# A change to a kernel

A Trainium2 kernel in raw Bass. Each change is traced through the code before it is run; then its result is given, and at the end why.

## The inputs

From the reference program:

~~~python
D_MODEL = 1024
BATCH = 1
SEQ = 256
DEPTH = 2
N_MEM = 256
EPS = 1e-6
A_WIDTH = 512
CONV_WIDTH = 3
POOL_WINDOWS = (2, 4, 8, 16)
POOL_GROUP = 128
B_WIDTH = 512
C_HEADS = 8
C_LATENT = 128
C_HEAD_DIM = 64
IDX_HEADS = 8
IDX_DIM = 64
DSA_TOPK_MAX = 256
Q_BLOCK = 128
REL_BUCKETS = 32
REL_MAX_DIST = 128
D_HEADS = 4
D_KEY = 128
D_VAL = 128
CHUNK = 64
X_HEADS = 4
X_HEAD_DIM = 256
N_KEYS = 128
N_EXPERTS = 16384
PEER_HEADS = 8
PEER_QDIM = 256
PEER_HALF = 128
PEER_TOPK = 16
PEER_BLOCK = 128
EVEN_SPLITS = (512, 512, 512, 512)
ODD_SPLITS = (1024, 128, 512, 64, 8, 512, 512, 512, 512)
EVEN_IN = 2048
ODD_IN = 3784
MIX_WIDTH = 1024
BLOCK = 128
MLA_HEADS = 8
MLA_Q_LORA = 256
MLA_KV_LORA = 128
MLA_NOPE = 64
MLA_ROPE = 32
MLA_V = 64
ROPE_BASE = 10000.0
DIL_HEADS = 8
DIL_HEAD_DIM = 64
DIL_PATTERNS = ((128, 1), (512, 4), (2048, 16))
SWA_Q_HEADS = 16
SWA_KV_HEADS = 2
SWA_HEAD_DIM = 64
SWA_WINDOW = 128
D_FF = -(-8 * D_MODEL // (3 * 256)) * 256
N_ODD = DEPTH // 2
def setup_inputs(seed=0):
    out = dict(first_inputs(seed))
    for name, value in second_inputs(seed + 1).items():
        if name != "x":
            out[name + "_2"] = value
    return out
def setup_inputs(seed=0):
    import zlib
    import numpy as np
    out = dict(_drawn_inputs(seed))
    spreads = {}
    factors = {'even_pool_scale': 2.901,
     'odd_kv_norm': 8.0,
     'odd_hg_norm': 6.684,
     'mem_norm': 5.988,
     'xattn_norm': 7.456,
     'peer_norm': 4.487,
     'e_q_norm_2': 7.498,
     'e_kv_norm_2': 4.002,
     'ffn_norm_2': 2.745,
     'o_sinks_2': 3.558}
    for name, (base, spread) in spreads.items():
        noise = np.random.default_rng([zlib.crc32(name.encode()), seed]).standard_normal(out[name].shape)
        drawn = base * np.exp(spread * noise) if base else spread * noise
        out[name] = __import__('jax').numpy.asarray(drawn.astype(out[name].dtype))
    for name, factor in factors.items():
        out[name] = (out[name] * factor).astype(out[name].dtype)
    return out
~~~

## The kernel

This version passes the check below. Parts that the changes do not touch are left out, as marked.

~~~python
from contextlib import ExitStack
import concourse.bass as bass
from concourse import mybir
import numpy as np
P = 128
T = 256
NT = T // P
D = 1024
DC = D // P
EPS = 1e-6
BLK = 1024
SLOTS = 2
NBUF = 4
BANKS = 4
ALL_BANKS = 8
# ... lines 16 to 18 left out
NEG = -1.0e30
# ... lines 20 to 23 left out
D_FF = 2816
FC = D_FF // P
# ... lines 26 to 43 left out
NORMS = [("mix0", DC, "mix_norm", 0), ("mem", DC, "mem_norm", 0), ("x0", DC, "xattn_norm", 0),
# ... lines 45 to 48 left out
NORM_NO = {n[0]: i for i, n in enumerate(NORMS)}
# ... lines 50 to 52 left out
        "mix2": "e_out", "ffn0": "ffn0d", "mix3": "o_out", "ffn1": "ffn1d"}
def attention_items(kind):
    heads = {"x0": 4, "x1": 4, "dsa": 8, "mla": 16, "swa": 16}[kind]
    return [(h, tt) for h in range(heads) for tt in range(NT)]
# ... lines 57 to 65 stand in the diff
    def g(key, reader):
        groups.append((key, reader))
    def lin(name, n, reader, per=1):
        for m in range(n):
            g((name, m), reader)
            for b in range(per):
                blocks.append(((name, m, b), (name, m)))
# ... lines 73 to 84 left out
        for tt in range(NT):
# ... lines 86 to 88 left out
    def keys_values(l):
        x = f"x{l}"
        lin(x + "k", 8, "act")
        if l == 0:
            norm(x)
        for hh in range(2):
# ... lines 95 to 101 stand in the diff
            keys_values(0)
        else:
            norm(x)
        lin(x + "q", 8, "act")
        att(x, "act")
        lin(x + "o", 8, "dve")
# ... lines 108 to 115 stand in the diff
            for tt in range(NT):
                for f in range(2):
                    g((p + "s", tt, b, f), "act")
        if l == 0:
            keys_values(1)
        for tt in range(NT):
# ... lines 122 to 160 left out
    for tt in range(NT):
        g(("iw", tt), "dve")
    levels(2, 4)
    for kp in range(4):
# ... lines 165 to 194 left out
    for m in range(13):
        g(("mla_in", m), "act")
        blocks.append((("mla_in", m, 0), ("mla_in", m)))
        if m == 6:
            g(("cq_sq",), "act")
        if m == 8:
            g(("ckv2_sq",), "act")
# ... lines 202 to 208 stand in the diff
            for s in range(2):
                g(("uq", h, s), "dve")
    blocks.append((("uk",), ("uk", 7)))
    for h in range(8):
        g(("uk", h), "act")
    blocks.append((("va",), ("va", NT - 1)))
    for tt in range(NT):
# ... lines 216 to 233 left out
    for tt in range(NT):
# ... lines 235 to 242 left out
def build_stacks(nc, x, mem, vecs, cst, w_stream, iw_w, sinks, rel_bias, c_cnt, c_neg, c_masks, c_bucket,
                 c_rope, c_dil, c_swa, out):
    groups, blocks = plan_groups()
    NO = {key: n for n, (key, _) in enumerate(groups)}
# ... lines 247 to 250 left out
    seen, rank = {"act": 0, "dve": 0}, []
# ... lines 252 to 254 left out
    bank_of, before, holder, turn = [], [], {}, 0
    for n, (key, _) in enumerate(groups):
# ... lines 257 to 263 left out
    with ExitStack() as ctx:
        def sb(name, shape, dt=F32):
            return ctx.enter_context(nc.sbuf_tensor(name, shape, dt))
        def sem(name):
            return ctx.enter_context(nc.semaphore(name))
        def stage(*wanted):
            with ExitStack() as scope:
                held = [scope.enter_context(nc.sbuf_tensor(name, [P] + list(shape), dt)) for name, shape, dt in wanted]
                return [t[tuple([slice(None)] * (len(w[1]) + 1))] for t, w in zip(held, wanted)]
        AR = 32768 - DC * T
# ... lines 274 to 276 left out
        MEM0, ATT0 = AR - 2 * DC * T, AR - 2 * DC * T - 9344
        _, memH, memL = stage(("mem_before", [MEM0], F32), ("memH", [DC, T], F32R), ("memL", [DC, T], F32R))
        _, att_L, att_P, att_PT, att_O, att_OTH, att_OTL = stage(
# ... lines 280 to 291 left out
        _, rel_bucket, rel_rows = stage(("rel_before", [MEM0 - 1024], F32), ("rel_bucket", [512], F32),
# ... lines 293 to 311 left out
                ("hg_KL0", [1024], F32), ("hg_KL1", [1024], F32), ("hg_dq", [512], F32), ("hg_dk", [512], F32),
                ("hg_dq1", [512], F32), ("hg_dk1", [512], F32),
                ("hg_mask", [8, 128], F32), ("hg_S", [8, 128], F32), ("hg_X", [4, 128], F32))
# ... lines 315 to 329 stand in the diff
        sb("arena", [P, 32768])
        (sq,) = stage(("sq", [DC, T], F32))
        (onehot,) = stage(("onehot", [16, P], F32))
        act_in, wgtH, wgtL = stage(("act_in", [4, T], F32), ("wgtH", [2, T], F32R), ("wgtL", [2, T], F32R))
# ... lines 334 to 351 left out
        relb_dram = nc.dram_tensor("relb_rows", [P, 8, 512], F32, kind="Internal").ap()
# ... lines 353 to 356 left out
        FULL = slice(None)
        hn, memn, pr_q, wgt = (hnH, hnL), (memH, memL), (pr_qH, pr_qL), (wgtH, wgtL)
# ... lines 359 to 366 left out
        group_done = sem("group_done")
        read_by = {"act": sem("read_by_act"), "dve": sem("read_by_dve")}
        bank_high = sem("bank_high")
        slot_in = [sem(f"slot_in{i}") for i in range(SLOTS)]
        w_high, w_low = sem("w_high"), sem("w_low")
        v_done = sem("v_done")
        values, highs = sem("values"), sem("highs")
        sq_done, hn_done, gathered = sem("sq_done"), sem("hn_done"), sem("squares_gathered")
        chain_v, chain_a = sem("chain_v"), sem("chain_a")
        x_in, mem_in, con_in, cst_in, cnt_in, odd_in_s, rb_in, ml_in, sw_in = [
            sem(n) for n in ("x_in", "mem_in", "tables_in", "small_weights_in", "cnt_in", "odd_consts_in", "relb_in", "mla_consts_in",
                             "swa_bias_in")]
        h_parked, h_back_in, kv_back_in = [sem(n) for n in ("h_parked", "h_back_in", "x1_kv_back_in")]
        kv_parked = [sem(f"x1_kv_parked{i}") for i in range(2)]
        zero_done, ev_y, pooled = sem("zero_done"), sem("ev_y"), sem("pooled")
        att_logits, att_probs = sem("att_logits"), sem("att_probs")
        tops, exps, picks = sem("tops"), sem("exps"), sem("picks")
        onehots, weighted, wgt_high, wgt_low = [sem(n) for n in ("onehots", "weighted", "wgt_high", "wgt_low")]
        u_done, u_read, g_done, g_read = [sem(n) for n in ("u_done", "u_read", "g_done", "g_read")]
        act_parked = [sem(f"act_parked{i}") for i in range(2)]
        act_back = [sem(f"act_back{i}") for i in range(4)]
        act_sums, dve_sums = sem("act_sums"), sem("dve_sums")
        bucket_in, table_out, rows_out = [sem(n) for n in ("bucket_in", "rel_table_out", "relb_rows_out")]
        lb_max, lb_exp = sem("lb_max"), sem("lb_exp")
        hg_sig, hg_ln, hg_diff, hg_exp, hg_prod = [sem(n) for n in ("hg_sig", "hg_ln", "hg_diff", "hg_exp", "hg_prod")]
# ... lines 392 to 404 stand in the diff
                return NO[(f"ffn{key[1]}d", key[2])] - 0.5
            return NO[(f"peer{key[1]}slotT", NT - 1)] if key[0] == "peer" else NO[key]
        def split_high(eng, b, i=0):
            eng.wait_ge(slot_in[b // 2 % SLOTS], i * 16 + 16 * (b // 4 + 1))
            if b >= NBUF:
                key = freed_by(b - NBUF)
                if key[0] == "act":
# ... lines 412 to 417 stand in the diff
                    eng.wait_ge(group_done, NO[key] + 1)
            eng.activation(wH[:, b % NBUF, :], raw(b), ACT.Copy).then_inc(w_high, 1)
        pools = [range(BNO[(f"peer{l}q", 8, 0)], BNO[(f"peer{l}u", 0)] + POOLED) for l in range(2)]
        def split_low(eng, b, i=0):
            if isinstance(i, int) and any(b in (r.start, r.stop) for r in pools):
                eng.wait_ge(w_low, b)
            eng.wait_ge(w_high, i * 4 + (b + 1))
# ... lines 425 to 438 left out
        def read_of(eng, key):
            n = NO[key]
            feed(eng, n)
            eng.wait_ge(read_by[reader[n]], rank[n])
        def filled(eng, key):
            feed(eng, NO[key])
            eng.wait_ge(group_done, NO[key] + 1)
# ... lines 446 to 466 left out
        def probs_done(eng, kind, j):
            if kind in ("x0", "x1"):
                read_of(eng, (kind, "S", j))
            else:
                feed(eng, NO[(kind, "S", j)])
                eng.wait_ge(att_probs, probs_base[kind] + j + 1)
        def added(eng, name, c=DC - 1):
# ... lines 474 to 479 left out
        def _(sp):
# ... lines 481 to 492 left out
            for c in range(0, DC, 2):
                sp.wait_ge(hn_done, DC * NORM_NO["final2"] + c + 2)
                sp.dma_start(out[:, c:c + 2, :], sq[:, c:c + 2, :]).then_inc(out_done, 16)
            sp.wait_ge(out_done, 16 * DC // 2)
        @block.gpsimd
        def _(pool):
            pool.dma_start(mem_raw, mem).then_inc(mem_in, 16)
            pool.dma_start(rel_bucket[0:32], c_bucket).then_inc(bucket_in, 16)
            for dst, src in ((iww[:, :, :], iw_w), (snk[:, :], sinks),
                             (rb[:, :], rel_bias)):
                pool.dma_start(dst, src).then_inc(cst_in, 16)
# ... lines 504 to 507 left out
            def park(l):
                pool.wait_ge(read_by["dve"], rank[NO[(f"x{l}o", DC - 1)]])
# ... lines 510 to 534 left out
            pool.wait_ge(group_done, NO[("x0q", 7)] + 1)
# ... lines 536 to 547 left out
            pool.wait_ge(group_done, NO[("iw", NT - 1)] + 1)
            pool.wait_ge(rows_out, 16)
            for tt in range(NT):
                src = bass.AP(tensor=relb_dram.tensor, offset=T - 1 - tt * P, ap=[[8 * 512 - 1, P], [512, 8], [1, T]])
                pool.dma_start(od_relb[:, tt * 8:(tt + 1) * 8, :], src).then_inc(rb_in, 16)
            pool.wait_ge(group_done, NO[("dsa", "OT", NT - 1, 1)] + 1)
            for buf in kv_parked:
                pool.wait_ge(buf, 16 * 6)
            pool.dma_start(x_k, x1k_dram).then_inc(kv_back_in, 16)
# ... lines 557 to 567 stand in the diff
                if i >= DEEP:
                    probs_done(pool, "swa", i - DEEP)
                span = att_span("swa", tt)
                pool.tensor_copy(att_L[:, i % DEEP, span:span + 1], snk[:, hd:hd + 1]).then_inc(sink_set, 1)
        @block.tensor
        def _(pe):
            at = [0]
            stands = [0]
            def bank(key):
                n = NO[key]
                assert n == at[0], (key, n, at[0])
                at[0] += 1
                reused(n)
                return psum[bank_of[n]]
            def reused(n):
                if before[n] is not None:
                    pe.wait_ge(read_by[reader[before[n]]], rank[before[n]])
            def w(key):
                b = BNO[key]
                if b >= stands[0]:
                    stands[0] = b + 1
                    pe.wait_ge(w_low, b + 1)
                return wH[:, b % NBUF, :], wL[:, b % NBUF, :]
# ... lines 591 to 597 left out
            def both(pair, *ix):
                return pair[0][ix], pair[1][ix]
            def norm(name, parts, ready, base):
                ps = bank(name)
                for c, part in enumerate(parts):
                    pe.wait_ge(ready, base + c + 1)
                    last = pe.matmul(ps[:, 0:T], ones, part, start=(c == 0), stop=(c == len(parts) - 1))
                last.then_inc(group_done, 1)
            def rms(name):
                i = NORM_NO[name]
                if name in GATHERED:
                    ps = bank(("norm", name))
                    pe.wait_ge(gathered, GATHERS * (GATHERED.index(name) + 1))
                    pe.matmul(ps[:, 0:T], ones, sq[:, 0, :], start=True, stop=False)
                    pe.wait_ge(sq_done, DC * i + DC)
                    pe.matmul(ps[:, 0:T], ones, sq[:, DC - 1, :], start=False, stop=True).then_inc(group_done, 1)
                    return
# ... lines 615 to 621 stand in the diff
                held = [bank((name, m)) for m in lead]
                for k in parts if lead else []:
                    for m, ps in zip(lead, held):
                        blk = w((name, m, 0))
                        if m == lead[0]:
                            first(k)
                        last = product(ps[0:width, 0:T], both(blk, FULL, slice(k * width, (k + 1) * width)),
                                       both(src, FULL, k), k == parts[0], k == parts[-1])
                        if k == parts[-1]:
                            last.then_inc(group_done, 1)
                for m in ms[len(lead):]:
# ... lines 633 to 652 stand in the diff
                pe.wait_ge(w_low, b + 1)
                for _ in range(turns):
                    pe.matmul(psum[bank_of[n]][:, :], wH[:, b % NBUF, 0:P], wH[:, b % NBUF, 0:512], start=True, stop=True)
            def attention(kind, q_of, k_of, v_of):
# ... lines 657 to 659 left out
                def turn_outputs(half, j):
                    read_of(pe, (kind, "O", j))
                    for tt in range(NT):
# ... lines 663 to 666 left out
                        last.then_inc(group_done, 1)
                for i in range(len(items) + ATT_LAG_O):
                    if i < len(items):
# ... lines 670 to 676 left out
                        last.then_inc(group_done, 1)
# ... lines 678 to 682 left out
                    if 0 <= j < len(items):
# ... lines 684 to 688 left out
                        last.then_inc(group_done, 1)
                    j = i - ATT_LAG_O
                    if 0 <= j < len(items):
# ... lines 692 to 698 left out
                        last.then_inc(group_done, 1)
# ... lines 700 to 709 left out
            def cross(l):
# ... lines 711 to 721 left out
                attention(x, lambda hd: [x_q[:, 2 * hd + c, :] for c in range(2)],
                          lambda hd: [x_k[:, 2 * hd + c, :] for c in range(2)],
                          lambda hd, s: x_v[:, s, hd * 256:(hd + 1) * 256])
                lin(x + "o", range(8), (att_OTH, att_OTL), first=turned(x))
            def peer(l):
# ... lines 727 to 733 stand in the diff
                            ps = bank((p + "s", tt, b, f))
                            for j in range(4):
                                hp = 4 * f + j
                                last = product(ps[:, j * P:(j + 1) * P],
                                               both(pr_q, FULL, 8 * b + hp, slice(tt * P, (tt + 1) * P)),
                                               both(w((p + "key", b)), FULL, slice(hp * P, (hp + 1) * P)), True, True)
                            last.then_inc(group_done, 1)
# ... lines 741 to 744 left out
                held = [max(n for n in range(n0) if bank_of[n] == b) for b in range(ALL_BANKS)]
                def evacuated(b):
                    pe.wait_ge(read_by[reader[held[b]]], rank[held[b]])
                def acts(i, c):
                    if isinstance(i, int) and 4 * i + c < BANKS:
                        evacuated(c)
                    else:
                        pe.wait_ge(u_read, i * 4 + (l * N_KEYS + c + 1 - BANKS))
                    pe.wait_ge(w_low, i * 4 + (b0 + c + 1))
                    blk = both((wH, wL), FULL, (b0 + c) % NBUF)
                    for k in range(DC):
                        last = product(psum[c % BANKS][:, 0:T], both(blk, FULL, slice(k * P, (k + 1) * P)),
                                       both(hn, FULL, k), k == 0, k == DC - 1)
                    last.then_inc(u_done, 1)
# ... lines 759 to 769 left out
                def outs(i, c):
# ... lines 771 to 773 left out
                    for tt in range(NT):
                        for half in range(2):
                            last = product(psacc[2 * tt + half][:, :],
                                           both(wgt, FULL, c % 2, slice(tt * P, (tt + 1) * P)),
                                           both(blk, FULL, slice(half * 512, (half + 1) * 512)),
                                           isinstance(i, int) and (i, c) == (0, 0), False)
# ... lines 780 to 794 stand in the diff
                with pe.Fori(1, T // 16) as i:
                    for j in range(4):
                        acts(i, AHEAD + j)
                        tokens(i, j)
                with pe.Fori(0, (N_KEYS - AHEAD - T // 4) // 4) as i:
# ... lines 800 to 808 left out
                for half in range(2):
                    for by in (act_sums, dve_sums):
                        pe.wait_ge(by, 2 * l + half + 1)
                    for c in range(4 * half, 4 * half + 4):
# ... lines 813 to 815 left out
                        last.then_inc(group_done, 1)
            def ffn(l):
# ... lines 818 to 820 left out
                held = [bank((f + "gu", m, s)) for m, s in pairs[0:LEAD]]
                for k in range(DC):
                    for (m, s), ps in zip(pairs, held):
# ... lines 824 to 828 left out
                        if k == DC - 1:
                            last.then_inc(group_done, 1)
                for m, s in pairs[LEAD:]:
                    ps = bank((f + "gu", m, s))
                    blk = w((f + "gu", m, s))
                    for k in range(DC):
# ... lines 835 to 842 stand in the diff
            pe.wait_ge(cst_in, 48)
            pe.wait_ge(bucket_in, 16)
            pe.matmul(ps[0:8, :], rb[:, :], rel_bucket[0:32], start=True, stop=True).then_inc(group_done, 1)
            lin("even_in", range(8), hn, first=lambda k: normed("mix0", k))
            rms("mem")
            lin("even_in", range(8, 16), hn)
            for j in range(4):
                ps = bank(("pool", j))
                pe.wait_ge(pooled, j + 1)
                product(ps[:, 0:T], both(w(("pool",)), FULL, slice(j * P, (j + 1) * P)),
                        both((poolH, poolL), FULL, j), True, True).then_inc(group_done, 1)
# ... lines 854 to 858 left out
            def level(*lvs):
                for lv in lvs:
# ... lines 861 to 864 left out
                    for half in range(2):
# ... lines 866 to 870 left out
                        last.then_inc(group_done, 1)
            def scores(tt):
                for hd in range(8):
                    r = slice(64 * (hd % 2), 64 * (hd % 2) + 64)
                    ps = bank(("is", tt, hd))
                    pe.matmul(ps[:, 0:T], od_iq[r, hd // 2, tt * P:(tt + 1) * P], od_ik[r, :],
                              start=True, stop=True).then_inc(group_done, 1)
# ... lines 878 to 887 left out
            last.then_inc(group_done, 1)
# ... lines 889 to 892 left out
            for tt in range(NT):
# ... lines 894 to 898 left out
                last.then_inc(group_done, 1)
# ... lines 900 to 915 left out
            last.then_inc(group_done, 1)
# ... lines 917 to 924 left out
            for hd in range(4):
# ... lines 926 to 929 left out
                pe.matmul(ps[:, P:T], od_hi[:, 1, c], hg_S[:, hd * 2 + 1, :], start=False,
                          stop=True).then_inc(group_done, 1)
# ... lines 932 to 938 left out
            for j in range(4):
# ... lines 940 to 946 left out
                last.then_inc(group_done, 1)
            pe.wait_ge(hg_y, 4)
            lin("odd_out", range(8), (od_yH, od_yL), first=lambda k: read_of(pe, ("yc", k)) if k < 4 else None,
                parts=(4, 5, 6, 7, 0, 1, 2, 3))
# ... lines 951 to 964 left out
            for b in range(4):
                for e in range(2):
                    for s in range(2):
# ... lines 968 to 973 left out
                        last.then_inc(group_done, 1)
            for hd in range(8):
                ps = bank(("uk", hd))
                product(ps[0:96, 0:T], both(w(("uk",)), FULL, slice(hd * 96, (hd + 1) * 96)),
                        both((ml_nH, ml_nL), FULL, 2), True, True).then_inc(group_done, 1)
            for tt in range(NT):
                ps = bank(("va", tt))
                product(ps[:, :], both((ml_nH, ml_nL), FULL, 2, slice(tt * P, (tt + 1) * P)),
                        both(w(("va",)), FULL, slice(0, 512)), True, True).then_inc(group_done, 1)
# ... lines 983 to 992 stand in the diff
            rms("mix3")
            lin("swa_in", range(9), hn, first=lambda k: normed("mix3", k))
# ... lines 995 to 1002 stand in the diff
            rms("final2")
            assert at[0] == len(groups)
        @block.scalar
        def _(act):
# ... lines 1007 to 1012 left out
            def take(key):
                assert reader[NO[key]] == "act" and rank[NO[key]] == reads[0] + 1, key
                reads[0] += 1
                return filled(act, key)
            def root(key, n, dst=root_sb):
                if key[0] == "norm" and key[1] not in ("mem", "x0"):
                    assert rank[NO[key]] == reads[0] + 1, key
                    reads[0] += 1
                    act.wait_ge(group_done, NO[key] + 1)
# ... lines 1022 to 1024 left out
                act.activation(dst, ps[:, 0:T], ACT.Sqrt, bias=eps,
                               scale=1.0 / n).then_inc(read_by["act"], 1)
            def high(dst, src, key=None):
# ... lines 1028 to 1032 left out
                act.activation(dst, src, ACT.Copy).then_inc(highs, 1)
            def high_of(key, dst, scale=1.0, src=lambda ps: ps[:, 0:T]):
                ps = filled(act, key)
                act.activation(dst, src(ps), ACT.Copy, scale=scale).then_inc(bank_high, 1)
            def squares(name):
                i = NORM_NO[name]
                src = mem_raw if name == "mem" else h
                act.activation(small[:, 81:82], eps, ACT.Sqrt)
                for c in range(DC):
# ... lines 1042 to 1053 left out
                    act.activation(sq[:, c, :], src[:, c, :], ACT.Square).then_inc(sq_done, 1)
                root(("norm", name), D)
                if name not in ("final", "final2"):
                    for c in range(DC):
                        high((memH if name == "mem" else hnH)[:, c, :], sq[:, c, :])
                        if c == 1:
                            feed(act, NO[("norm", name)] + 1)
# ... lines 1061 to 1066 stand in the diff
                def halves_of(half):
                    for tt in range(NT):
                        high_of((kind, "OT", tt, half), att_OTH[:, half * 4:half * 4 + 4, tt * P:(tt + 1) * P],
                                src=lambda ps: ps[:, :].rearrange("p (a b) -> p a b", a=4))
                act.activation(small[:, 82:83], eps, ACT.Exp)
                for i in range(len(items) + ATT_LAG_O):
                    if i < len(items):
                        hd, tt = items[i]
                        span = att_span(kind, tt)
                        b = base + i
                        if kind in ("x0", "x1"):
                            ps = take((kind, "S", i))
                        feed(act, NO[(kind, "S", i)])
                        if kind in ("mla", "swa"):
                            read_of(act, (kind, "S", i))
                        else:
                            act.wait_ge(att_logits, b + 1)
                        if i >= DEEP:
                            act.wait_ge(group_done, NO[(kind, "PT", i - DEEP)] + 1)
                        if i >= 8:
                            read_of(act, (kind, "O", i - 8))
                        nmax, total = small[:, i % 8:i % 8 + 1], small[:, 8 + i % 8:9 + i % 8]
                        if kind in ("x0", "x1"):
                            act.activation(att_P[:, i % DEEP, 0:span], ps[:, 0:span], ACT.Exp, bias=nmax,
                                           accum_out=total).then_inc(read_by["act"], 1)
                        else:
                            ext = span + (1 if kind == "swa" else 0)
                            if kind == "swa":
                                act.wait_ge(sink_set, i + 1)
                            act.activation(att_P[:, i % DEEP, 0:ext], att_L[:, i % DEEP, 0:ext], ACT.Exp, bias=nmax,
                                           scale=-1.0, accum_out=total).then_inc(att_probs, 1)
                    j = i - ATT_LAG_PT
                    if 0 <= j < len(items):
                        hd, tt = items[j]
                        span = att_span(kind, tt)
                        ps = take((kind, "PT", j))
                        if j >= DEEP:
                            act.wait_ge(group_done, NO[(kind, "O", j - DEEP)] + 1)
                        act.activation(att_PT[:, j % DEEP, 0:span], ps[:, 0:span], ACT.Copy).then_inc(read_by["act"], 1)
                    if i - ATT_LAG_OT == len(items) // 2 - 1:
                        halves_of(0)
                halves_of(1)
            def cross(l):
# ... lines 1110 to 1119 left out
                for m in range(8):
                    copy((x + "q", m), x_q[:, m, :], scale=X_SCALE)
                attention(x)
            def peer(l):
# ... lines 1124 to 1130 stand in the diff
                            copy((p + "s", tt, b, f),
                                 pr_s[:, tt, 8 * b + 4 * f:8 * b + 4 * f + 4, :].rearrange("p a b -> p (a b)"), cols=512)
                if l == 0:
                    for m in range(8):
# ... lines 1135 to 1145 left out
                def acted(i, c):
                    act.wait_ge(u_done, i * 4 + (l * N_KEYS + c + 1))
                    if l or not isinstance(i, int) or 4 * i + c >= 2:
                        act.wait_ge(act_parked[c % 2], i * 32 + 16 * (l * N_KEYS // 2 + c // 2))
                    act.activation(act_out[:, c % 2, :], psum[c % BANKS][:, 0:T],
                                   ACT.Gelu_apprx_tanh).then_inc(u_read, 1)
                    split_high(act, b0 + NBUF + c, i)
                    act.wait_ge(u_read, i * 4 + (l * N_KEYS + c + 1))
                    act.dma_start(act_dram[bass.ds(i * 4 + c, 1)].rearrange("a p t -> p a t"),
                                  act_out[:, c % 2, :].unsqueeze(1)).then_inc(act_parked[c % 2], 16)
                def gated(i, j):
                    act.wait_ge(g_done, i * 4 + (l * T // 4 + j + 1))
                    act.activation(gates[:, :, bass.ds(i * 16 + 4 * j, 4)],
                                   psacc[j][:, :].rearrange("p (t n) -> p n t", t=4), ACT.Copy).then_inc(g_read, 1)
# ... lines 1160 to 1163 left out
                def weights_high(i, c):
                    act.wait_ge(weighted, i * 4 + (l * N_KEYS + c + 1))
                    if not isinstance(i, int) or 4 * i + c >= 2:
                        act.wait_ge(v_done, i * 4 + (l * N_KEYS + c - 1))
                    act.activation(wgtH[:, c % 2, :].unsqueeze(1), gates[:, bass.ds(i * 4 + c, 1), :],
# ... lines 1169 to 1186 stand in the diff
                with act.Fori(0, T // 16) as i:
                    for j in range(4):
                        acted(i, AHEAD + j)
# ... lines 1190 to 1215 left out
                for half in range(2):
                    act.activation(sums[:, 0, half * 512:(half + 1) * 512], psacc[half][:, :],
                                   ACT.Copy).then_inc(act_sums, 1)
            def ffn(l):
                f = f"ffn{l}"
                squares(f)
                for m in range(FC):
# ... lines 1223 to 1225 left out
                    act.activation(ff_s[:, m % 2, :], ps[:, 0:T], ACT.Silu).then_inc(read_by["act"], 1)
# ... lines 1227 to 1235 left out
            act.activation(rel_rows[0:8], ps[0:8, :], ACT.Copy).then_inc(read_by["act"], 1)
            for m in range(16):
                dst = ev_pv[:, m, 16:272] if m < 4 else (ev_u, ev_c, ev_b)[(m - 4) % 3][:, (m - 4) // 3, :]
# ... lines 1239 to 1262 left out
            def scores(tt):
                for hd in range(8):
# ... lines 1265 to 1268 left out
                    act.activation(od_rel[:, i % 2, :], ps[:, 0:T], ACT.Relu,
                                   scale=64 ** -0.5).then_inc(read_by["act"], 1)
            odd_in(CKV)
            act.wait_ge(read_by["act"], reads[0])
# ... lines 1273 to 1275 left out
            act.wait_ge(read_by["act"], reads[0])
# ... lines 1277 to 1297 left out
            act.wait_ge(read_by["act"], reads[0])
# ... lines 1299 to 1307 left out
            act.wait_ge(read_by["act"], reads[0])
# ... lines 1309 to 1316 left out
            attention("dsa")
            for j in range(4):
                high_of(("yc", j), od_yH[:, j, :])
            cross(1)
            peer(1)
# ... lines 1322 to 1330 stand in the diff
                        act.activation(sq[:, c, :], src, ACT.Square).then_inc(cq_sq_s, 1)
                if m == 6:
                    root(("cq_sq",), 256)
# ... lines 1334 to 1338 left out
            for tt in range(NT):
                copy(("vb", tt), ml_vB[:, tt, :], cols=512)
            for hd in range(8):
                copy(("uk", hd), ml_k[0:64, hd, :], rows=64)
            for tt in range(NT):
                copy(("va", tt), ml_vA[:, tt, :], cols=512)
# ... lines 1345 to 1352 stand in the diff
            ffn(1)
            squares("final2")
            assert reads[0] == seen["act"]
        @block.vector
        def _(dve):
# ... lines 1358 to 1363 left out
            def take(key):
                assert reader[NO[key]] == "dve" and rank[NO[key]] == reads[0] + 1, key
                reads[0] += 1
                return filled(dve, key)
# ... lines 1368 to 1374 left out
            def low_of(key, dst, part, src=lambda ps: ps[:, 0:T]):
                ps = take(key)
                dve.wait_ge(bank_high, both_no[key] + 1)
                dve.tensor_tensor(dst, src(ps), part.bitcast(F32), ALU.subtract).then_inc(read_by["dve"], 1)
            def rms(name):
                _, _, gain, col = NORMS[NORM_NO[name]]
                src = mem_raw if name == "mem" else h
                dst = h if name == "final" else sq
# ... lines 1383 to 1387 left out
                dve.wait_ge(read_by["act"], rank[n])
# ... lines 1389 to 1405 left out
            def add(name, nxt):
                for m in range(DC):
                    ps = take((ADDS[name], m))
                    dve.tensor_tensor(h[:, m, :], h[:, m, :], ps[:, 0:T], ALU.add).then_inc(read_by["dve"], 1)
                    gather(nxt, m - 1)
            def attention(kind):
# ... lines 1412 to 1414 left out
                def halves_of(half):
                    for tt in range(NT):
                        place = (FULL, slice(half * 4, half * 4 + 4), slice(tt * P, (tt + 1) * P))
                        low_of((kind, "OT", tt, half), att_OTL[place], att_OTH[place],
                               src=lambda ps: ps[:, :].rearrange("p (a b) -> p a b", a=4))
                for i in range(len(items) + ATT_LAG_O):
                    if i < len(items):
# ... lines 1422 to 1431 left out
                        else:
# ... lines 1433 to 1436 left out
                            if kind == "dsa":
                                dve.scalar_tensor_tensor(L[:, 0:span], ps[:, 0:span], scale, bias, ALU.mult,
                                                         ALU.add).then_inc(read_by["dve"], 1)
                                dve.wait_ge(read_by["dve"], reads[0])
# ... lines 1441 to 1446 left out
                            else:
                                last.then_inc(read_by["dve"], 1)
                    j = i - ATT_LAG_O
                    if 0 <= j < len(items):
# ... lines 1451 to 1455 left out
                        dve.tensor_scalar(att_O[:, tt, hd * hv:(hd + 1) * hv], ps[:, 0:hv], inv, None,
                                          ALU.mult).then_inc(read_by["dve"], 1)
# ... lines 1458 to 1460 left out
            def peer(l):
# ... lines 1462 to 1523 left out
                def rows(i, j):
# ... lines 1525 to 1615 left out
            for k in range(4):
                s = 1 << k
                lo = 2 * s - 1
# ... lines 1619 to 1814 left out
def _tables():
# ... lines 1816 to 1846 left out
    swa = np.stack([np.where(near[:, tt], -8 * sl * dist[:, tt], 8 * NEG) for sl in slopes for tt in range(NT)],
                   1).astype(f)
    return dict(cst=cst, c_cnt=cnt, c_neg=neg, c_masks=masks, c_bucket=onehot, c_rope=rope, c_dil=dil, c_swa=swa)
def _weight_stream(a):
    def cut(wt, cols, width=P):
# ... lines 1852 to 1855 left out
    even, odd, mla = a["even_w_in"][0], a["odd_w_in"][0], a["e_w_in_2"][0]
# ... lines 1857 to 1868 left out
    groups, blocks = plan_groups()
    out = np.zeros((len(blocks), P, BLK), np.float32)
    for n, (key, _) in enumerate(blocks):
# ... lines 1872 to 1878 left out
        elif name in ("x0k", "x1k"):
            b = chunk(a["xattn_wkv"][int(name[1])], m)
        elif name in ("x0v", "x1v"):
            wv = a["xattn_wkv"][int(name[1])][:, D + m * 512:D + (m + 1) * 512]
            b = cut(wv[key[2] * 256:(key[2] + 1) * 256], slice(None))
        elif name in ("x0q", "x1q"):
            b = chunk(a["xattn_wq"][int(name[1])], m)
        elif name in ("x0o", "x1o"):
            b = chunk(a["xattn_wo"][int(name[1])], m)
        elif name in ("peer0q", "peer1q"):
            b = chunk(a["peer_wq"][int(name[4])], m)
        elif name in ("peer0key", "peer1key"):
            keys = a["peer_keys"][int(name[4])].reshape(16, P, P)[8 * m:8 * m + 8]
            b = keys.transpose(2, 0, 1).reshape(P, -1)
        elif name in ("peer0u", "peer1u"):
            u = a["peer_u"][int(name[4])][m * P:(m + 1) * P]
            b = u.reshape(P, DC, P).transpose(2, 1, 0).reshape(P, -1)
        elif name in ("peer0v", "peer1v"):
# ... lines 1897 to 1927 left out
        elif name in ("ffn0gu", "ffn1gu"):
            b = chunk(a["f_w_gate_up_2"][int(name[3])], key[2] * FC + m)
        elif name in ("ffn0d", "ffn1d"):
            rows = slice(key[2] * 1024, min((key[2] + 1) * 1024, D_FF))
# ... lines 1932 to 1973 left out
~~~

## The check

Each version is built for the chip and then run in the instruction-level simulator with its race detector on. The run must end, and the outputs must be finite and agree with the reference within bounds. A version can fail by a data race, a semaphore race, a deadlock, NaN or inf, wrong values, a read of memory that it has not written, or a refusal by the build. The simulator fills memory that was never written with NaN and refuses most reads of bytes that still belong to an earlier tile.

## Change 1, to the kernel above

~~~diff
--- before.py
+++ after.py
@@ -57,9 +57,11 @@
 ATT_LAG_PT, ATT_LAG_O = 3, 6
 ATT_LAG_OT = ATT_LAG_O + 2
 DEEP = 4
+ROWS = [("x0v", 0), ("x0v", 1), ("x1v", 0), ("x1v", 1), ("vb",)]
 AHEAD = 40
 POOLED = AHEAD + 3
 LEAD = 3
+PEER_MS = range(9), range(9, 16)
 CKV, IK, IQ, HQ, HF, HG = 8, 9, range(10, 14), range(14, 18), range(18, 22), range(22, 26)
 def plan_groups():
     groups, blocks = [], []
@@ -95,7 +97,7 @@
             for tt in range(NT):
                 g((x + "v", hh, tt), "act")
             for kp in range(4):
-                blocks.append(((x + "v", hh, kp), (x + "v", hh, NT - 1)))
+                blocks.append(((x + "v", hh, kp), ("rows", x + "v", hh, kp) if kp < 3 else (x + "v", hh, NT - 1)))
     def cross(l):
         x = f"x{l}"
         if l == 0:
@@ -108,8 +110,8 @@
     def peer(l):
         p = f"peer{l}"
         norm(p)
-        for b in range(2):
-            for m in range(8 * b, 8 * b + 8):
+        for b, ms in enumerate(PEER_MS):
+            for m in ms:
                 g((p + "q", m), "both")
                 blocks.append(((p + "q", m, 0), (p + "q", m)))
             blocks.append(((p + "key", b), (p + "s", NT - 1, b, 1)))
@@ -202,7 +204,7 @@
     for tt in range(NT):
         g(("vb", tt), "act")
     for kp in range(4):
-        blocks.append((("vb", kp), ("vb", NT - 1)))
+        blocks.append((("vb", kp), ("rows", "vb", kp) if kp < 3 else ("vb", NT - 1)))
     for b in range(4):
         blocks.append((("uq", b), ("uq", 2 * b + 1, 1)))
         for h in (2 * b, 2 * b + 1):
@@ -315,15 +317,16 @@
         hg_QL, hg_KL, hg_k = [hg_QL0, hg_QL1], [hg_KL0, hg_KL1], od_hf
         hg_dqs, hg_dks = [hg_dq, hg_dq1], [hg_dk, hg_dk1]
         hg_o = hg_A.rearrange("p (a b) -> p a b", a=4)
-        ml_cq, ml_ckv, ml_kr, ml_qB, ml_kB, ml_vB, ml_nH, ml_nL, ml_q, ml_k, ml_vA, ml_rope, ml_t, ml_neg, \
+        ml_cq, ml_ckv, ml_kr, ml_qB, ml_vB, ml_nH, ml_nL, ml_q, ml_k, ml_vA, ml_rope, ml_t, ml_neg, \
             ml_dil, ml_nf = stage(
                 ("ml_cq", [2, 256], F32), ("ml_ckv", [256], F32), ("ml_kr", [2, 256], F32), ("ml_qB", [4, 256], F32),
-                ("ml_kB", [4, 256], F32), ("ml_vB", [2, 512], F32),
+                ("ml_vB", [2, 512], F32),
                 ("ml_nH", [3, 256], F32R), ("ml_nL", [3, 256], F32R), ("ml_q", [8, 256], F32),
                 ("ml_k", [8, 256], F32), ("ml_vA", [2, 512], F32), ("ml_rope", [2, 256], F32),
                 ("ml_t", [2, 256], F32), ("ml_neg", [2, 256], F32), ("ml_dil", [16, 256], F32),
                 ("ml_nf", [3, 256], F32))
-        sw_q, sw_k, sw_v, sw_bias = stage(("sw_q", [8, 256], F32), ("sw_k", [256], F32), ("sw_v", [2, 128], F32),
+        _, ml_kB = stage(("ml_before", [MEM0], F32), ("ml_kB", [2, 4, 256], F32))
+        sw_q, sw_k, sw_v, sw_bias = stage(("sw_q", [8, 256], F32), ("sw_k", [2, 256], F32), ("sw_v", [2, 128], F32),
                                           ("sw_bias", [32, 256], F32))
         ff_s, ff_f, ff_aH, ff_aL = stage(("ff_s", [2, 256], F32), ("ff_f", [2, 256], F32),
                                          ("ff_aH", [FC, 256], F32R), ("ff_aL", [FC, 256], F32R))
@@ -392,13 +395,16 @@
         ho_sq_s, silu_s, hg_y = sem("ho_squares"), sem("hg_silu"), sem("hg_y")
         ckv_sq_s, ckvn_s, rel_used = sem("ckv_sq"), sem("ckvn"), sem("rel_used")
         cq_sq_s, mla_n, mla_qk, ff_low = sem("cq_sq"), sem("mla_normed"), sem("mla_qk"), sem("ff_low")
+        zero_rows = sem("zero_rows")
         sinks_turned = sem("sinks_turned")
         eps_set, sink_set = sem("eps_set"), sem("sink_set")
-        out_done, ffd_done = sem("out_done"), sem("ffn_down_block_done")
+        out_done, ffd_done, rows_done = sem("out_done"), sem("ffn_down_block_done"), sem("row_block_done")
         def freed_by(b):
             return blocks[b][1]
         def last_read(b):
             key = freed_by(b)
+            if key[0] == "rows":
+                return NO[(*key[1:-1], 0)] - 0.5
             if key[0] == "act":
                 return len(groups)
             if key[0] == "ffd":
@@ -412,6 +418,8 @@
                     eng.wait_ge(u_done, i * 4 + (key[1] * N_KEYS + key[2] + 1))
                 elif key[0] == "peer":
                     eng.wait_ge(v_done, i * 4 + (key[1] * N_KEYS + key[2] + 1))
+                elif key[0] == "rows":
+                    eng.wait_ge(rows_done, 3 * ROWS.index(key[1:-1]) + key[-1] + 1)
                 elif key[0] == "ffd":
                     eng.wait_ge(ffd_done, 16 * key[1] + 2 * key[2] + key[3] + 1)
                 else:
@@ -557,11 +565,20 @@
             pool.dma_start(x_v, x1v_dram).then_inc(kv_back_in, 16)
             park(1)
             added(pool, "peer1")
+            pool.memset(ml_kB[64:128, 0], 0.0).then_inc(zero_rows, 1)
+            pool.memset(ml_kB[0:64, 1], 0.0).then_inc(zero_rows, 1)
+            pool.wait_ge(zero_rows, 1)
+            pool.memset(ml_q[96:128], 0.0).then_inc(zero_rows, 1)
+            pool.wait_ge(zero_rows, 3)
+            pool.memset(ml_k[96:128], 0.0).then_inc(zero_rows, 1)
             pool.dma_start(ml_neg, c_neg).then_inc(ml_in, 16)
             pool.dma_start(ml_rope, c_rope).then_inc(ml_in, 16)
             pool.dma_start(ml_dil, c_dil).then_inc(ml_in, 16)
             added(pool, "ffn0")
+            pool.memset(sw_k[64:128, 0], 0.0).then_inc(zero_rows, 1)
+            pool.memset(sw_k[0:64, 1], 0.0).then_inc(zero_rows, 1)
             pool.dma_start(sw_bias, c_swa).then_inc(sw_in, 16)
+            pool.wait_ge(zero_rows, 6)
             pool.wait_ge(sinks_turned, 1)
             read_of(pool, ("mla", "OT", NT - 1, 1))
             for i, (hd, tt) in enumerate(attention_items("swa")):
@@ -615,7 +632,7 @@
                 norm(("norm", name), [sq[:, c, :] for c in range(DC)], sq_done, DC * i)
             def normed(name, c):
                 pe.wait_ge(hn_done, DC * NORM_NO[name] + c + 1)
-            def lin(name, ms, src, nk=DC, per=1, width=P, rows=T, first=None, parts=None):
+            def lin(name, ms, src, nk=DC, per=1, width=P, rows=T, first=None, ready=None, parts=None):
                 ms = list(ms)
                 parts = list(parts or range(nk))
                 lead = ms[0:LEAD] if first is not None else []
@@ -633,20 +650,24 @@
                     ps = bank((name, m))
                     for k in range(nk):
                         blk = w((name, m, k // 8))
+                        if ready and m == ms[0]:
+                            ready(k)
                         last = product(ps[0:width, 0:T], both(blk, FULL, slice(k % 8 * width, (k % 8 + 1) * width)),
                                        both(src, FULL, k), k == 0, k == nk - 1)
                         if nk > DC and k in (7, 15):
                             last.then_inc(ffd_done, 1)
                     last.then_inc(group_done, 1)
             def token_major(keys, wkeys, src, cols=512, first=0):
-                for tt, key in enumerate(keys, first):
-                    ps = bank(key)
-                    for k in range(DC):
-                        per = DC // len(wkeys)
-                        rhs = both(w(wkeys[k // per]), FULL, slice(k % per * cols, (k % per + 1) * cols))
+                held, per = [bank(key) for key in keys], DC // len(wkeys)
+                for k in range(DC):
+                    rhs = both(w(wkeys[k // per]), FULL, slice(k % per * cols, (k % per + 1) * cols))
+                    for tt, ps in enumerate(held, first):
                         last = product(ps[:, 0:cols], both(src, FULL, k, slice(tt * P, (tt + 1) * P)), rhs,
                                        k == 0, k == DC - 1)
-                    last.then_inc(group_done, 1)
+                        if k == DC - 1:
+                            last.then_inc(group_done, 1)
+                    if len(keys) == NT and len(wkeys) == 4 and k in (1, 3, 5):
+                        last.then_inc(rows_done, 1)
             def spin(turns):
                 b, n = stands[0], at[0]
                 reused(n)
@@ -727,7 +748,7 @@
                 p = f"peer{l}"
                 rms(p)
                 for b in range(2):
-                    lin(p + "q", range(8 * b, 8 * b + 8), hn, first=(lambda k: normed(p, k)) if b == 0 else None)
+                    lin(p + "q", PEER_MS[b], hn, first=(lambda k: normed(p, k)) if b == 0 else None)
                     read_of(pe, (p + "q", 8 * b + 7))
                     for tt in range(NT):
                         for f in range(2):
@@ -780,15 +801,19 @@
                     last.then_inc(v_done, 1)
                 for j in range(4):
                     acts(0, j)
-                with pe.Fori(1, AHEAD // 4) as i:
+                with pe.Fori(1, AHEAD // 4 - 1) as i:
                     for j in range(4):
                         acts(i, j)
+                for j in range(2):
+                    acts(0, AHEAD - 4 + j)
                 for tt in range(NT):
                     ps = bank((p + "slotT", tt))
                     pe.wait_ge(picks, NT * l + tt + 1)
                     for k, src in enumerate((pr_g[tt], pr_i1[tt], pr_i2[tt])):
                         last = pe.transpose(ps[:, k * P:(k + 1) * P], src.rearrange("p a b -> p (a b)"), ident)
                     last.then_inc(group_done, 1)
+                for j in range(2):
+                    acts(0, AHEAD - 2 + j)
                 for j in range(4):
                     acts(0, AHEAD + j)
                     tokens(0, j)
@@ -835,8 +860,7 @@
                         last = product(ps[:, 0:T], both(blk, FULL, slice(k * P, (k + 1) * P)), both(hn, FULL, k),
                                        k == 0, k == DC - 1)
                     last.then_inc(group_done, 1)
-                pe.wait_ge(ff_low, FC * (l + 1))
-                lin(f + "d", range(8), (ff_aH, ff_aL), nk=FC)
+                lin(f + "d", range(8), (ff_aH, ff_aL), nk=FC, ready=lambda k: pe.wait_ge(ff_low, FC * l + k + 1))
             pe.wait_ge(con_in, 32)
             rms("mix0")
             ps = bank(("relb",))
@@ -983,10 +1007,9 @@
             read_of(pe, ("va", 1))
             spin(6)
             pe.wait_ge(mla_qk, 8)
-            def half_rows(buf, c, lo):
-                return buf[64 * lo:64 * lo + 64, c, :]
-            attention("mla", lambda hd: [ml_q[0:96, hd, :]] if hd < 8 else [half_rows(ml_qB, (hd - 8) // 2, hd % 2)],
-                      lambda hd: [ml_k[0:96, hd, :]] if hd < 8 else [half_rows(ml_kB, (hd - 8) // 2, hd % 2)],
+            pe.wait_ge(zero_rows, 4)
+            attention("mla", lambda hd: [ml_q[:, hd, :]] if hd < 8 else [ml_qB[:, (hd - 8) // 2, :]],
+                      lambda hd: [ml_k[:, hd, :]] if hd < 8 else [ml_kB[:, hd % 2, (hd - 8) // 2, :]],
                       lambda hd, s: (ml_vA if hd < 8 else ml_vB)[:, s, (hd % 8) * 64:(hd % 8 + 1) * 64])
             lin("e_out", range(8), (att_OTH, att_OTL), first=turned("mla"))
             ffn(0)
@@ -995,8 +1018,8 @@
             token_major([("sv", tt) for tt in range(NT)], [("sv",)], hn, cols=128)
             spin(6)
             read_of(pe, ("sv", 1))
-            attention("swa", lambda hd: [half_rows(sw_q, hd % 8, hd // 8)],
-                      lambda hd: [sw_k[64 * (hd // 8):64 * (hd // 8) + 64, :]],
+            pe.wait_ge(zero_rows, 6)
+            attention("swa", lambda hd: [sw_q[:, hd % 8, :]], lambda hd: [sw_k[:, hd // 8, :]],
                       lambda hd, s: sw_v[:, s, (hd // 8) * 64:(hd // 8 + 1) * 64])
             lin("o_out", range(8), (att_OTH, att_OTL), first=turned("swa"))
             ffn(1)
@@ -1061,6 +1084,10 @@
             def copy(key, dst, rows=P, cols=T, scale=1.0):
                 ps = take(key)
                 act.activation(dst, ps[0:rows, 0:cols], ACT.Copy, scale=scale).then_inc(read_by["act"], 1)
+            def copy_halves(key, dst):
+                ps = take(key)
+                act.activation(dst[0:64, 0], ps[0:64, 0:T], ACT.Copy)
+                act.activation(dst[64:128, 1], ps[64:128, 0:T], ACT.Copy).then_inc(read_by["act"], 1)
             def attention(kind):
                 items = attention_items(kind)
                 base = att_base[kind]
@@ -1124,7 +1151,7 @@
                 p = f"peer{l}"
                 squares(p)
                 for b in range(2):
-                    for m in range(8 * b, 8 * b + 8):
+                    for m in PEER_MS[b]:
                         high_of((p + "q", m), pr_q[0][:, m, :])
                     for tt in range(NT):
                         for f in range(2):
@@ -1169,18 +1196,22 @@
                                    ACT.Copy).then_inc(wgt_high, 1)
                 for j in range(4):
                     acted(0, j)
-                with act.Fori(1, AHEAD // 4 - 1) as i:
+                with act.Fori(1, AHEAD // 4 - 2) as i:
                     for j in range(4):
                         acted(i, j)
+                for j in range(2):
+                    acted(0, AHEAD - 8 + j)
                 for tt in range(NT):
                     act.wait_ge(tops, NT * l + tt + 1)
                     act.activation(pr_e[tt], pr_e[tt], ACT.Exp).then_inc(exps, 1)
                 for j in range(4):
-                    acted(0, AHEAD - 4 + j)
+                    acted(0, AHEAD - 6 + j)
                 for tt in range(NT):
                     ps = take((p + "slotT", tt))
                     act.activation(slotT[:, :, tt * P:(tt + 1) * P], ps[:, 0:3 * P].rearrange("p (a b) -> p a b", a=3),
                                    ACT.Copy).then_inc(read_by["act"], 1)
+                for j in range(2):
+                    acted(0, AHEAD - 2 + j)
                 act.wait_ge(h_parked, 16 * (l + 1))
                 for buf in kv_parked:
                     act.wait_ge(buf, 16 * 6)
@@ -1322,9 +1353,12 @@
             squares("final")
             squares("mix2")
             ml = [ml_cq[:, 0, :], ml_cq[:, 1, :], ml_ckv, ml_kr[0:96, 0, :], ml_kr[0:96, 1, :]] + [
-                b[:, m, :] for b in (ml_qB, ml_kB) for m in range(4)]
+                ml_qB[:, m, :] for m in range(4)]
             for m in range(13):
-                copy(("mla_in", m), ml[m], rows=96 if m in (3, 4) else P)
+                if m < 9:
+                    copy(("mla_in", m), ml[m], rows=96 if m in (3, 4) else P)
+                else:
+                    copy_halves(("mla_in", m), ml_kB[:, :, m - 9, :])
                 if m == 2:
                     act.wait_ge(read_by["act"], reads[0])
                     for c, src in enumerate((ml_cq[:, 0, :], ml_cq[:, 1, :], ml_ckv)):
@@ -1345,8 +1379,9 @@
             attention("mla")
             ffn(0)
             squares("mix3")
-            for m in range(9):
-                copy(("swa_in", m), sw_q[:, m, :] if m < 8 else sw_k)
+            for m in range(8):
+                copy(("swa_in", m), sw_q[:, m, :])
+            copy_halves(("swa_in", 8), sw_k)
             for tt in range(NT):
                 copy(("sv", tt), sw_v[:, tt, :], cols=P)
             attention("swa")
~~~

### Trace

1. Inventory, in diff order.
 - `ROWS`, `PEER_MS`: new constants.
 - `x?v` and `vb` plan entries: blocks kp 0..2 get freeing key `("rows", ..., kp)`.
 - Peer plan: queries split 9+7 instead of 8+8, so `key` block 0 moves behind q8.
 - Stages: `ml_kB` becomes `[2,4,256]` at `MEM0`, the `ml_` buffers after it shift down, and `sw_k` becomes `[2,256]`.
 - `zero_rows`, `rows_done`: new semaphores; `last_read` and `split_high` get a rows branch.
 - Pool: six memsets and their waits.
 - PE: `ready` in `lin`, `token_major` with k outermost, `PEER_MS`, acts rearranged around slotT, 128-row attention operands.
 - ACT: `copy_halves`, `PEER_MS`, acted rearranged, new `mla_in` and `swa_in` copies.

2. Rows keys. For `("rows","x0v",0,2)`, `key[1:-1]` is `("x0v",0)`, which is in `ROWS`; for `("rows","vb",1)` it is `("vb",)`, also there. `NO[(*key[1:-1], 0)]` gives `("x0v",0,0)` and `("vb",0)`, both real groups. PE has per = 8//4 = 2, so k=1,3,5 end blocks 0,1,2, each after both tt. The waits are 3*index+kp+1: 1,2,3 for the first entry, 13,14,15 for vb. PE's order x0v, x1v, vb matches `ROWS`. Block 3 still uses group_done of tt=1, issued at k=7. At k=1,3,5 no group_done is attached, so no instruction gets two increments. Whether another left-out call has NT keys and four wkeys is not printed.

3. `token_major` takes both banks first. `bank` asserts n == at[0]; tt 0 and 1 are consecutive groups, so it holds. The two accumulations interleave; the Trainium skill says a first_mm clears only its own bank and quadrants, and consecutive groups take different banks by the rotation as far as it is shown. Both group_done increments come in order at k=7.

4. Can the earlier feeding lock? `squares` does `feed(act, NO[("norm", name)] + 1)` at c==1; for x0 that number is v(0,0). Blocks of x0v hh=1 kp 0..2 have last_read(b-4) = v00-0.5 < v00, so ACT now waits rows_done 1..3 in the middle of squares("x0"). PE has already done norm x0, since `root` waited for it. It then needs x0v hh=0 kp 0..3, whose slots are freed by x0k 4..7, all numbered below the norm; ACT has split those highs at its earlier feed. It also needs `memn`, which x0k already used, and banks whose ACT readers rank earlier. The low halves come from DVE's own feed, by the same numbers; DVE's feed place in `rms` is left out. Nothing printed makes PE's k=5 depend on ACT highs c>=2. No cycle is shown.

5. `PEER_MS`. Scores b=0 read queries 0..7 and PE waits q7; b=1 waits q15. ACT iterates `PEER_MS[b]` in plan order. DVE's loop is left out; among DVE groups q0..q15 keep their order whichever split it uses, so `take` holds there. `pools` starts at `BNO[(q,8,0)]`, now one earlier, with key0 inside the range. `split_low` waits `w_low >= b` at r.start, so the handoff to the Pool follows the moved index.

6. PE acts: 0..3, Fori(1,9) gives 4..35, then 36,37, slotT, 38,39, then 40... ACT: 0..3, Fori(1,8) gives 4..31, then 32,33, exps, 34..37, slotT, 38,39. All 40 are covered once in each.
 - acted(37) waits u_done 38, and PE has issued 38 acts before slotT.
 - acts(37) needs w_low b0+38; the high of b0+37 comes from acted(33), which precedes exps.
 - picks may need exps; exps need only tops and acted up to 33, so DVE can reach picks while PE waits.
 - acts(38) needs the high from acted(34), before ACT's slotT.
 - acted(0,32) waits act_parked[0] at 16*(64l+16); the loop form would give 8*32 = 256, the same.
 - Banks: 36 % 4 = 0, as the loop had. u_read for 36 is 33.

 The rearrangement closes on these counts.

7. `ready`: at m=0 each k waits ff_low FC*l+k+1; at k=21 that is FC*(l+1), the old wait. With `first` None, lead is empty and ms[0] goes through the second loop. A low is high subtracted from a value, so ff_low k also implies the high. This relies on DVE incrementing in m order, which is left out. The d blocks are fed by group number as before, so PE waiting inside group d0 holds up no producer.

8. Space. The `ml_` buffers add up to 16384 words without kB; `ATT0` is 30720-4096-9344 = 17280, so they end below the attention area. `ml_kB` is 2048 words at `MEM0`, exactly memH. Last memH readers are x1's keys and values in peer 0. Pool's memsets follow `added(pool, "peer1")`, and ACT's writes come after squares("mix2"), behind the same addition. `sw_k` is words 2048..2560, under the `ml_` and `ff_` buffers; its memsets follow `added(pool, "ffn0")`, by when PE has read both. `sw_bias` ends at 11008.

9. Values in the 128-row products. `copy_halves` writes rows 0:64 of plane 0 and 64:128 of plane 1; the memsets write 64:128 of plane 0 and 0:64 of plane 1. Together both planes are fully written, without overlap. Head 8+2c+lo reads `ml_kB[:, lo, c]`, and (hd-8)%2 equals hd%2. `ml_qB` and `sw_q` are written on all 128 rows, so the zero half meets finite numbers. `ml_q` and `ml_k` get rows 96:128 zeroed; the rest is the old 0:96. Swa uses plane hd//8, as the old half did. Start partitions are 0, 64 and 96.

10. zero_rows. Increments come from Pool only: 1,2 for kB, 3 for q, 4 for k, 5,6 for sw_k. `pool.wait_ge(zero_rows, 1)` follows two issued memsets; is it ambiguous? All increments are on one queue, which the Trainium skill calls strict FIFO, and the disjoint regions need nothing from that wait. PE waits 4 before mla and 6 before swa; 5 and 6 come after ffn0, behind mla. The Pool waits 3 and 6 are already issued increments, so none stalls for ever.

11. `copy_halves` increments read_by only on its second activation. ACT is FIFO, so that completion stands for the first one, and PE's later `read_of(pe, ("va", 1))` and `("sv", 1)` lie behind it. `take` counts one read per group, keeping the final assert on reads[0].

12. Weighing: no printed line yields a fault. The riskiest new accesses are the full 128-row reads of `ml_k` and `ml_kB`, closed by `pe.wait_ge(zero_rows, 4)`; the next is ACT's early wait on rows_done in squares("x0"), closed by last_read of x0k 4..7. The remaining doubt is DVE's left-out feeds and the left-out `token_major` calls. The forecast is that the version passes.

Verdict before the run: it passes the check (chance of passing: 82 in 100).

### Result

The version passed the check.

## Why change 1 passed

A near version failed with a data race:

~~~text
RaceCondition: Serialization hazard (Pool instruction with Q7 core 2 writing SBUF partitions 96-111 then Pool instruction with Q7 core 0 writing SBUF partitions 96-111): the earlier instruction is Pool instruction #167 and engine Pool is only synchronized with Pool instructions through #165 when the current instruction issues; two Q7 cores both reading, or both writing, the same 16 SBUF partitions at the same time can corrupt data and hang the Pool engine (seen on trn2 hardware). Make the Pool engine wait for the earlier instruction's completion before it issues the current one.
Earlier instruction:
[cut]
~~~

From that version to this one:

~~~diff
--- before.py
+++ after.py
@@ -318,12 +318,13 @@
         hg_dqs, hg_dks = [hg_dq, hg_dq1], [hg_dk, hg_dk1]
         hg_o = hg_A.rearrange("p (a b) -> p a b", a=4)
-        ml_cq, ml_ckv, ml_kr, ml_qB, ml_kB, ml_vB, ml_nH, ml_nL, ml_q, ml_k, ml_vA, ml_rope, ml_t, ml_neg, \
+        ml_cq, ml_ckv, ml_kr, ml_qB, ml_vB, ml_nH, ml_nL, ml_q, ml_k, ml_vA, ml_rope, ml_t, ml_neg, \
             ml_dil, ml_nf = stage(
                 ("ml_cq", [2, 256], F32), ("ml_ckv", [256], F32), ("ml_kr", [2, 256], F32), ("ml_qB", [4, 256], F32),
-                ("ml_kB", [2, 4, 256], F32), ("ml_vB", [2, 512], F32),
+                ("ml_vB", [2, 512], F32),
                 ("ml_nH", [3, 256], F32R), ("ml_nL", [3, 256], F32R), ("ml_q", [8, 256], F32),
                 ("ml_k", [8, 256], F32), ("ml_vA", [2, 512], F32), ("ml_rope", [2, 256], F32),
                 ("ml_t", [2, 256], F32), ("ml_neg", [2, 256], F32), ("ml_dil", [16, 256], F32),
                 ("ml_nf", [3, 256], F32))
+        _, ml_kB = stage(("ml_before", [MEM0], F32), ("ml_kB", [2, 4, 256], F32))
         sw_q, sw_k, sw_v, sw_bias = stage(("sw_q", [8, 256], F32), ("sw_k", [2, 256], F32), ("sw_v", [2, 128], F32),
                                           ("sw_bias", [32, 256], F32))
@@ -567,5 +568,7 @@
             pool.memset(ml_kB[64:128, 0], 0.0).then_inc(zero_rows, 1)
             pool.memset(ml_kB[0:64, 1], 0.0).then_inc(zero_rows, 1)
+            pool.wait_ge(zero_rows, 1)
             pool.memset(ml_q[96:128], 0.0).then_inc(zero_rows, 1)
+            pool.wait_ge(zero_rows, 3)
             pool.memset(ml_k[96:128], 0.0).then_inc(zero_rows, 1)
             pool.dma_start(ml_neg, c_neg).then_inc(ml_in, 16)
@@ -576,4 +579,5 @@
             pool.memset(sw_k[0:64, 1], 0.0).then_inc(zero_rows, 1)
             pool.dma_start(sw_bias, c_swa).then_inc(sw_in, 16)
+            pool.wait_ge(zero_rows, 6)
             pool.wait_ge(sinks_turned, 1)
             read_of(pool, ("mla", "OT", NT - 1, 1))
~~~

The weakest place is the Pool's zeroing. `pool.memset(ml_kB[64:128, 0], 0.0)` starts at partition 64, so Q7 core 2 writes 96-111. `pool.memset(ml_q[96:128], 0.0)` starts at 96, so core 0 writes 96-111. The tensors are disjoint, but the partitions are shared, and the Trainium skill states that consecutive Pool instructions are not a barrier between Q7 cores. The rule against two cores on the same 16 partitions comes from the message.

`pool.wait_ge(zero_rows, 1)` holds the `ml_q` memset, third in issue order, until the first `ml_kB` memset has completed. The near version lacks it; its message names core 2 and then core 0 on 96-111, which among the printed Pool compute instructions only a start at 64 followed by a start at 96 gives.

The same clash recurs later. `sw_k[64:128, 0]` puts core 2 on 96-111 after `ml_k[96:128]` put core 0 there; PE's wait for 4 before mla, and then `added(pool, "ffn0")`, likely order these, though `added`'s body is left out. The `tensor_copy` into `att_L[:, ...]` starts at 0 and puts other cores there; `pool.wait_ge(zero_rows, 6)` closes that.

The near version's `ml_` stage, 16384 + 2048 = 18432 words, also passes `ATT0` = 17280. The move of `ml_kB` to `MEM0` removes this; its effect in the near version is not shown.

On a chip. No chip run of this version is shown, and a pass in the simulator leaves that open.

The trace in hindsight. The forecast was right, but the deciding place was passed over with a wrong reason. Step 10 is false in the last clause of this sentence: "All increments are on one queue, which the Trainium skill calls strict FIFO, and the disjoint regions need nothing from that wait." Different tensors still share partitions 96-127, cores 2-3 in the first `ml_kB` memset and 0-1 in the `ml_q` memset, so that wait is what keeps these two apart. The missing barrier between cores, stated above, contradicts it.

Step 12 accordingly names the full-row reads as riskiest and omits this. Step 8's recount holds: 16384 words, below 17280. Steps 2, 4, 5, 7 and 12 rested partly on left-out `token_major` calls, DVE loops and feeds; the pass settles those for the simulator.

To carry over. When neighbouring Pool instructions start at different partitions, count the Q7 cores from each operand's start and check that a completion wait separates any two that put different cores on the same 16 partitions, even for disjoint tensors.
